# A change to a kernel

A Trainium2 kernel in raw Bass. Each change is traced through the code before it is run; then its result is given, and at the end why.

## The inputs

From the reference program:

~~~python
D_MODEL = 1024
BATCH = 1
SEQ = 256
DEPTH = 2
GRID_W = 64
ROPE_THETA = 10000.0
EPS = 1e-6
Q_BLOCK = 128
MLA_HEADS = 8
MLA_Q_LORA = 256
MLA_KV_LORA = 128
MLA_NOPE = 64
MLA_ROPE = 32
MLA_V = 64
MLA_QK = MLA_NOPE + MLA_ROPE
GQA_HEADS = 8
GQA_KV_HEADS = 2
GQA_HEAD_DIM = 64
POOL_WINDOWS = (2, 4, 8, 16)
POOL_GROUPS = 4
POOL_GROUP = 128
POOL_WIDTH = POOL_GROUPS * POOL_GROUP
N_BRANCH = 3
MLA_OUT = MLA_HEADS * MLA_V
GQA_OUT = GQA_HEADS * GQA_HEAD_DIM
D_FF = 2816
CONV_W = 3
IN_SIZES = (MLA_Q_LORA, MLA_KV_LORA, MLA_ROPE,
            GQA_HEADS * GQA_HEAD_DIM, GQA_KV_HEADS * GQA_HEAD_DIM, GQA_KV_HEADS * GQA_HEAD_DIM,
            POOL_WIDTH, N_BRANCH * D_MODEL)
IN_WIDTH = (MLA_Q_LORA + MLA_KV_LORA + MLA_ROPE
            + (GQA_HEADS + 2 * GQA_KV_HEADS) * GQA_HEAD_DIM
            + POOL_WIDTH + N_BRANCH * D_MODEL)
N_MIXERS = 4
HEAD_DIM = 64
N_HEADS = D_MODEL // HEAD_DIM
ROT_DIM = HEAD_DIM // 4
ROPE_THETA_2 = 500000.0
N_HEADS_DIL = 8
def setup_inputs(seed=0):
    out = dict(first_inputs(seed))
    for name, value in second_inputs(seed + 1).items():
        if name != "x":
            out[name + "_2"] = value
    return out
def setup_inputs(seed=0):
    import zlib
    import numpy as np
    out = dict(_drawn_inputs(seed))
    spreads = {}
    factors = {'mla_q_norm_g': 5.753,
     'mla_kv_norm_g': 3.21,
     'mla_q_head_g': 5.183,
     'mla_k_head_g': 4.9,
     'gqa_q_head_g': 5.758,
     'gqa_k_head_g': 5.49,
     'ffn_conv_b': 4.636,
     'g_ple_2': 30.18}
    for name, (base, spread) in spreads.items():
        noise = np.random.default_rng([zlib.crc32(name.encode()), seed]).standard_normal(out[name].shape)
        drawn = base * np.exp(spread * noise) if base else spread * noise
        out[name] = __import__('jax').numpy.asarray(drawn.astype(out[name].dtype))
    for name, factor in factors.items():
        out[name] = (out[name] * factor).astype(out[name].dtype)
    return out
~~~

## The kernel

This version passes the check below. Parts that the changes do not touch are left out, as marked.

~~~python
from contextlib import ExitStack
import numpy as np
import concourse.bass as bass
from concourse import mybir
F32 = mybir.dt.float32
F32R = mybir.dt.float32r
I32 = mybir.dt.int32
ALU = mybir.AluOpType
ACT = mybir.ActivationFunctionType
AXIS_X = mybir.AxisListType.X
P = 128
SEQ = 256
TT = SEQ // P
D = 1024
# ... lines 15 to 18 left out
MLA_QK = NOPE + ROPE
GQA_H, GQA_KV, HD = 8, 2, 64
# ... lines 21 to 29 left out
DIL_N = 2 * P + 2 * P
PLE = 256
GRID_W = 64
PANEL = 512
UNIT = 1024
# ... lines 35 to 44 left out
def panels_of(first, last, width=PANEL):
# ... lines 46 to 88 left out
SKEWED = 4
BY_HALVES = ("dil_out", "out")
def weight_units():
    units, loads, at = [], [], 0
    for name, layer, source, rows, panels in weight_plan():
        kts = rows // P
        own = []
        for n, panel in enumerate(panels):
# ... lines 97 to 100 left out
            for k0 in first + list(range(len(first), kts, step)):
                nk = 1 if k0 in first else min(step, kts - k0)
# ... lines 103 to 154 left out
def constants():
# ... lines 156 to 175 left out
    order, parts = dilated_order(), []
# ... lines 177 to 187 left out
KTS = {p[0]: p[3] // P for p in weight_plan()}
# ... lines 189 to 191 left out
STAGE_MIX, STAGE_FFN = (0, 2), (1, 3)
STAGE_SB, STAGE_DIL = 4, 7
STAGE_FF, STAGE_PLE = (5, 8), (6, 9)
# ... lines 195 to 228 left out
class Plan:
# ... lines 230 to 232 left out
        self.units, self.loads, self.total = weight_units()
# ... lines 234 to 250 left out
    def add(self, *step):
        self.steps.append(step)
    def after(self, units, what):
        self.due.append([units, what])
    def prefetch(self, n, last=None):
# ... lines 256 to 296 left out
        units = self.own_units(name, l)[:SKEWED]
# ... lines 298 to 336 left out
    def post_normed(self, g, name, l, units, into, take, extra, fill=None):
# ... lines 338 to 357 left out
        add = self.add
# ... lines 359 to 402 left out
    def first_pass(self, name, l):
        units = self.own_units(name, l)[-SKEWED:]
# ... lines 405 to 409 left out
    def mixing(self, l):
        g = STAGE_MIX[l]
        add = self.add
# ... lines 413 to 500 left out
        self.whole("out", l, None, SKEWED)
        units = self.first_pass("out", l)
# ... lines 503 to 509 left out
        turns, last = self.turns(g, 0), units[-1] + SKEWED
        self.cap = last - 2
# ... lines 512 to 515 left out
        self.cap = last - 1
# ... lines 517 to 522 left out
        self.cap = last
        self.late_low.add(last)
# ... lines 525 to 534 left out
        add("split_low", last)
        self.cap = last + 1
# ... lines 537 to 552 left out
    def stick_breaking(self):
        add, g, n_pairs = self.add, STAGE_SB, SB_H // 2
# ... lines 555 to 558 left out
        product = self.linear("sb_out", 0, None, SKEWED)
# ... lines 560 to 586 left out
    def second_ffn(self, l):
        add = self.add
# ... lines 589 to 594 left out
        self.whole("ff_out", l, self.y_panel(STAGE_PLE[l]), SKEWED + 1)
# ... lines 596 to 602 left out
            add("take_gate", l, panel)
            if l + 1 == DEPTH:
                add("store", panel)
            elif panel:
                self.half_done(STAGE_DIL, 1)
            else:
                self.after(2, lambda: self.half_done(STAGE_DIL, 0))
        self.post_normed(STAGE_PLE[l], "ff_out", l, self.first_pass("ff_out", l), "ple_gate", take_gate, (("keep", l),),
                         lambda: embed(1))
        if l + 1 < DEPTH:
            self.whole("ple_gate", l, take_gate)
            return
# ... lines 615 to 626 stand in the diff
        self.after(5, lambda: add("dil_scales"))
        def turn_late():
            if late:
                add("dil_turn", *late.pop())
        def take(panel):
            add("take_dt", panel // 2, panel % 2)
            turn_late()
            late.append((panel // 2, panel % 2))
        self.whole("dil_qk", 0, take)
        values = self.linear("dil_values", 0, lambda hp: add("take_dv", hp))
        product = self.own_units("dil_out", 0)
        next(values)
# ... lines 639 to 686 left out
        self.eng, self.own, self.n, self.met = eng, own, 0, {}
    def wait_ge(self, sem, value):
        if self.met.get(sem.name, 0) < value:
            self.met[sem.name] = value
            self.eng.wait_ge(sem, value)
# ... lines 692 to 707 left out
class Kernel:
# ... lines 709 to 711 left out
        self.units, self.loads = self.plan.units, self.plan.loads
        self.sems = {}
        self.memory()
    def sem(self, name):
        if name not in self.sems:
            self.sems[name] = self.ctx.enter_context(self.nc.semaphore(name))
        return self.sems[name]
    def at(self, *step):
        return self.plan.place[step]
    def panel_done(self, q, name, l, panel):
        q.wait_ge(self.sem("w_used"), self.plan.panel_end[name, l, panel])
# ... lines 723 to 727 left out
    def acc(self, name, panel, l=0):
# ... lines 729 to 731 left out
    def memory(self):
        sb = self.sb
        small = (("consts", N_HELD), ("stat", 320), ("minus_half", 32), ("cols", DEPTH * (N_FIRST_COLS + N_SECOND_COLS)),
                 ("rstd_row", SEQ), ("angles", 64), ("dil_tables", 4 * TT * DIL_ROT // 2))
        self.consts, self.stat, self.half, self.cols, self.r_row, self.angles, self.dil_tables = (
# ... lines 737 to 740 left out
        self.x = by_token(sb("residual", TT * D))
        self.junk = [sb(f"squares{i}", PANEL) for i in range(TT)]
        self.diag = self.junk[0][:, 0:TT * P]
        self.rows = sb("rows", D)
        self.raw = [sb(f"w_raw{i}", UNIT) for i in range(RAW_SLOTS)]
        self.wh = [sb(f"w_high{i}", UNIT, F32R) for i in range(SPLIT_SLOTS)]
        self.wl = [sb(f"w_low{i}", UNIT, F32R) for i in range(SPLIT_SLOTS)]
        first = by_part(sb("x_parts", 2 * DK * SEQ, F32R))
        self.scr = sb("scratch", 4 * UNIT)
        psum = self.ctx.enter_context(self.nc.psum_tensor("psum", [P, 8 * PANEL], F32))[:, :]
        self.bank = [psum[:, i * PANEL:(i + 1) * PANEL] for i in range(8)]
        self.slot = [psum[:, 2 * i * PANEL:2 * (i + 1) * PANEL] for i in range(4)]
        self.xn = self.y = by_token(self.scr[:, 0:TT * D])
        self.arriving = by_tile(self.scr[:, 0:DK * SEQ])
        self.mix, self.ffn, self.up_sums = [], [], []
        for l in range(DEPTH):
            self.mix.append(self.mixing_memory(l))
            with ExitStack() as ctx:
                self.ffn.append([by_tile(sb(f"ffn_{i}_{l}", FT * SEQ, F32R, ctx)) for i in ("high", "low")])
# ... lines 760 to 766 left out
        for l in range(DEPTH):
            with ExitStack() as ctx:
                a = [by_tile(sb(f"ff_{i}_{l}", D_FF_2 // P * SEQ, F32R, ctx)) for i in ("high", "low")]
                emb = by_tile(sb(f"ple_turned_{l}", PLE // P * SEQ, F32, ctx))
                e = [by_tile(sb(f"ple_{i}_{l}", 2 * SEQ, F32R, ctx)) for i in ("high", "low")]
                self.ff.append((a, emb, e, by_token(sb(f"ple_up_{l}", TT * D, F32, ctx))))
    def mixing_memory(self, l):
        m = {}
        with ExitStack() as ctx:
            sb = lambda name, floats, dt=F32: self.sb(f"{name}_{l}", floats, dt, ctx)
            m["gates"] = sb("gates", 3 * TT * D)
# ... lines 778 to 788 left out
            m["mixed"] = [by_tile(sb(f"mixed_{i}", DK * SEQ, F32R)) for i in ("high", "low")]
# ... lines 790 to 804 left out
    def stick_memory(self):
        with ExitStack() as ctx:
            sb = lambda name, floats, dt=F32: self.sb(name, floats, dt, ctx)
            self.sb_q, self.sb_k = by_tile(sb("sb_q", DK * SEQ)), by_tile(sb("sb_k", DK * SEQ))
            self.sb_v = by_token(sb("sb_v", TT * D))
            self.sb_out = [by_tile(sb(f"sb_out_{i}", DK * SEQ, F32R)) for i in ("high", "low")]
# ... lines 811 to 813 left out
            self.sb_fails = [[part(sb(f"sb_fail_{what}{i}", 2 * NZ, F32R)) for what in ("high", "low")] for i in range(2)]
# ... lines 815 to 817 left out
    def dilated_memory(self):
        with ExitStack() as ctx:
# ... lines 820 to 825 left out
            self.dil_out = [by_tile(sb(f"dil_out_{i}", 4 * SEQ, F32R)) for i in ("high", "low")]
# ... lines 827 to 838 left out
        at = DEPTH * N_FIRST_COLS + l * N_SECOND_COLS
# ... lines 840 to 849 left out
    def unit_view(self, held, u):
        return held[u["n"] % SPLIT_SLOTS][:, 0:u["w"] * u["nk"]]
# ... lines 852 to 860 left out
    def sync(self, eng):
        q = Queue(eng, None)
        dram, sem = self.dram, self.sem
# ... lines 864 to 869 left out
        for step in self.plan.steps:
# ... lines 871 to 903 left out
            elif kind == "load_positions":
                q.wait_ge(sem("w_used"), self.plan.panel_end["ffn_down", 1, 1])
# ... lines 906 to 911 left out
            elif kind == "load_ff":
                l, = key
                q.wait_ge(sem("y_added"), self.at("y_add", STAGE_FF[l], 1, 1))
                q.wait_ge(sem("w_used"), self.plan.panel_end["dil_out" if l else "sb_out", 0, 1])
# ... lines 916 to 918 left out
                              ).then_inc(sem("small_loaded"), 16)
            elif kind == "load_dil":
                q.wait_ge(sem("w_used"), self.plan.panel_end["ple_gate", 0, 1])
                q.wait_ge(sem("x_gated"), self.at("take_gate", 0, 1))
                eng.dma_start(self.rows, dram["second_rows"][1, 0].partition_broadcast(P)
                              ).then_inc(sem("gains_loaded"), 16)
                at = CONSTS["dil_add"][0]
                n = TT * (DIL_N + SEQ)
                eng.dma_start(self.dil_mask, dram["consts"][:, at:at + n]).then_inc(sem("masks_loaded"), 16)
            elif kind == "store":
                panel, = key
                q.wait_ge(sem("x_gated"), self.at("take_gate", DEPTH - 1, panel))
# ... lines 931 to 940 stand in the diff
        return to_order(out), got if len(got.shape) > 2 else in_order(got)
    def units_of(self, load):
        return max(u["n"] for u in self.units if u["load"] == load) + 1
    def operands(self, u):
        name, l = u["name"], u["layer"]
        if name in ("proj", "gates_early", "gates"):
            return self.features[STAGE_MIX[l]]
        if name == "up_q":
            return self.mix[l]["gqa_out"]
        if name == "up_kv":
            return [a[:, 2:3, :] for a in self.mix[l]["gqa_out"]]
        if name == "branch_gqa":
# ... lines 953 to 980 left out
    def operand_ready(self, q, u, k, t):
        name, l, sem, at = u["name"], u["layer"], self.sem, self.at
        if name in ("proj", "gates_early", "gates") and l == 0:
            q.wait_ge(sem("arrived_low"), k + 1)
        elif name in ("proj", "gates_early", "gates"):
            q.wait_ge(sem("features_low"), at("turn", STAGE_MIX[l], k // 2))
        elif name in ("up_q", "up_kv"):
            q.wait_ge(sem("lora_low"), at("lora", l, 1 if name == "up_kv" else 0))
        elif name in ("branch_gqa", "branch_mla"):
            q.wait_ge(sem("head_low"), at("head_out", l, (0 if name == "branch_gqa" else GQA_H // 2) + k // 2 * 2))
        elif name == "branch_pool":
            q.wait_ge(sem("pool_low"), at("pool_mix", l, k))
        elif name == "out":
            q.wait_ge(sem("merged_low"), at("merge", l, k // 2))
        elif name == "ffn_up":
            q.wait_ge(sem("tokens_low"), at("low_t", STAGE_FFN[l], t, k // 2))
        elif name == "ffn_down":
            q.wait_ge(sem("ffn_low"), at("ffn_split", l, k // 4))
        elif name in ("sb_in", "sb_values"):
            q.wait_ge(sem("features_low"), at("turn", STAGE_SB, k // 2))
        elif name == "sb_out":
            q.wait_ge(sem("sb_low"), at("sb_low", k))
        elif name in ("dil_qk", "dil_values"):
            q.wait_ge(sem("features_low"), at("turn", STAGE_DIL, k // 2))
        elif name == "dil_out":
            q.wait_ge(sem("dil_low"), at("dil_low", k))
        elif name == "ff_in":
            q.wait_ge(sem("tokens_low"), at("low_t", STAGE_FF[l], t, k // 2))
        elif name == "ff_out":
            q.wait_ge(sem("ff_low"), self.ff_panels(l, self.ff_panel(k)))
        elif name == "ple_up":
            q.wait_ge(sem("emb_low"), at("emb", l))
        elif name == "ple_gate":
            q.wait_ge(sem("tokens_low"), at("low_t", STAGE_PLE[l], t, k // 2))
    def tensor(self, eng):
        q = Queue(eng, None)
        sem, at, bank = self.sem, self.at, self.bank
        ident, ones = self.const("ident"), self.const("ones")
        free = {}
        def acquire(*banks):
            for b in banks:
                if b in free:
                    q.wait_ge(*free[b])
        def turn(out, src):
            return eng.transpose(out, src, ident)
        def turn_pairs(src, blocks, rows, banks, taken):
            for n in range(0, blocks, 2):
                b = banks[(n // 2) % len(banks)]
                acquire(b)
# ... lines 1030 to 1038 left out
        for step in self.plan.steps:
            kind, key = step[0], step[1:]
            if kind == "mm":
                u = self.units[key[0]]
                w, kts = u["w"], KTS[u["name"]]
                s = slot_of(u["name"], u["layer"], u["panel"])
                acc = self.slot[s]
                blocks = key[1:] or tuple(range(TT))
                high, low = self.operands(u)
                wh, wl = (self.unit_view(a, u).rearrange("p (k n) -> p k n", n=w) for a in (self.wh, self.wl))
# ... lines 1049 to 1051 left out
                if u["k0"] == 0 and len(blocks) == TT:
                    acquire(2 * s, 2 * s + 1)
                elif u["k0"] == 0:
                    acquire(2 * s + blocks[0])
                if by_feature and u["name"] in WIDE:
                    parts = self.wide_features(u)
                    for j in range(u["nk"]):
                        k = u["k0"] + j
                        self.operand_ready(q, u, k, blocks[-1])
                        for f in range(w // P):
                            eng.matmul(acc[:, f * PANEL:(f + 1) * PANEL], wh[:, j, f * P:(f + 1) * P],
                                       parts[:, k, :, :].rearrange("p s n -> p (s n)"), start=k == 0, stop=False,
                                       skip_group_check=True)
                    for j in range(u["nk"]):
                        k = u["k0"] + j
                        for f in range(w // P):
# ... lines 1068 to 1073 stand in the diff
                    self.operand_ready(q, u, k, blocks[-1])
                    end = k == kts - 1
                    if by_feature:
                        for f in range(w // P):
                            cut = slice(f * P, (f + 1) * P)
                            o = acc[:, f * SEQ:(f + 1) * SEQ]
                            eng.matmul(o, wh[:, j, cut], high[:, k, :], start=k == 0 and f % 2 == 0, stop=False,
                                       skip_group_check=True)
                            eng.matmul(o, wh[:, j, cut], low[:, k, :], start=False, stop=False, skip_group_check=True)
                            d = eng.matmul(o, wl[:, j, cut], high[:, k, :], start=False, stop=end,
                                           skip_group_check=True)
                    else:
                        for t in blocks:
                            cut = slice(t * P, (t + 1) * P)
                            o = acc[:, t * PANEL:t * PANEL + w]
                            eng.matmul(o, high[:, k, cut], wh[:, j, :], start=k == 0, stop=False,
                                       skip_group_check=True)
                            eng.matmul(o, high[:, k, cut], wl[:, j, :], start=False, stop=False,
                                       skip_group_check=True)
                            d = eng.matmul(o, low[:, k, cut], wh[:, j, :], start=False, stop=end,
                                           skip_group_check=True)
                if blocks[-1]:
                    d.then_inc(sem("w_used"), 1)
# ... lines 1097 to 1106 left out
            elif step in self.turned_panels():
# ... lines 1108 to 1112 left out
                acquire(2 * s, 2 * s + 1)
# ... lines 1114 to 1124 left out
            elif kind == "turn":
# ... lines 1126 to 1128 left out
                acquire(b)
# ... lines 1130 to 1135 left out
            elif kind == "turn_t":
# ... lines 1137 to 1143 left out
                acquire(b)
# ... lines 1145 to 1152 left out
            elif kind == "row":
                q.wait_ge(sem("consts_loaded"), 32)
                acquire(7)
# ... lines 1156 to 1161 left out
            elif kind == "lora":
# ... lines 1163 to 1166 left out
                acquire(b)
# ... lines 1168 to 1184 left out
            elif kind in ("mla_turn_k", "mla_turn_q"):
# ... lines 1186 to 1189 left out
                acquire(b)
# ... lines 1191 to 1196 left out
            elif kind == "scores":
# ... lines 1198 to 1212 left out
                for i in range(2):
                    acquire(4 + i)
# ... lines 1215 to 1219 left out
            elif kind == "p_turn":
                l, n = key
                for i in range(2):
                    prob = self.mix[l]["prob"][n % 2][i]
                    q.wait_ge(sem("p_normed"), 2 * (at("p_norm", l, n) - 1) + i + 1)
                    acquire(6 + i)
# ... lines 1226 to 1231 left out
            elif kind == "av":
# ... lines 1233 to 1235 left out
                for pair in (n, n + 1):
                    c = slice((pair - n) * SEQ, (pair - n + 1) * SEQ)
                    for kt in range(TT):
                        for i in range(2):
# ... lines 1240 to 1244 left out
                            d = eng.matmul(bank[6][HD * i:HD * i + HD, c], val,
                                           m["probt"][pair % 2][i][:, kt * SEQ:(kt + 1) * SEQ],
                                           start=kt == 0, stop=kt == TT - 1, skip_group_check=True)
                d.then_inc(sem("headed"), 1)
                free[6] = (sem("head_low"), at("head_out", l, n))
            elif kind == "pool_mix":
# ... lines 1251 to 1254 left out
                acquire(b)
# ... lines 1256 to 1258 left out
            elif kind == "merge":
# ... lines 1260 to 1262 left out
                acquire(b)
# ... lines 1264 to 1273 left out
            elif kind == "sb_a":
# ... lines 1275 to 1278 left out
                acquire(2 * b, 2 * b + 1)
                q.wait_ge(sem("sb_consts_ready"), 1)
                mask = self.sb_tri[:, 3:4, :].to_broadcast([P, 2, P])
                for i in range(2):
                    own = z[:, i, :].rearrange("p (c n) -> p c n", n=P)[:, 0:3:2, :]
                    eng.matmul(own, self.sb_tri[:, 2, :], mask, start=True, stop=False, skip_group_check=True)
                for i in range(2):
                    rows = slice(HD * i, HD * i + HD)
                    eng.matmul(z[:, i, 0:SEQ], self.sb_k[rows, j, 0:P], self.sb_q[rows, j, :], start=False, stop=True,
                               skip_group_check=True)
                    d = eng.matmul(z[:, i, SEQ:NZ], self.sb_k[rows, j, P:SEQ], self.sb_q[rows, j, P:SEQ], start=False,
                                   stop=True, skip_group_check=True)
                d.then_inc(sem("z_ready"), 1)
            elif kind == "sb_c":
# ... lines 1293 to 1295 left out
                for part, fail in enumerate(self.sb_fails[j % 2]):
                    q.wait_ge(sem(("fail_high_ready", "fail_low_ready")[part]), at("sb_b", j))
                    for i in range(2):
                        eng.matmul(z[:, i, 0:NZ], self.sb_tri[:, 0, :], fail[:, i, :], start=False, stop=True,
                                   skip_group_check=True)
                        d = eng.matmul(z[:, i, P:SEQ], self.sb_tri[:, 1, :], fail[:, i, SEQ:NZ], start=False, stop=True,
                                       skip_group_check=True)
                d.then_inc(sem("later_summed"), 1)
                free[2 * b] = free[2 * b + 1] = (sem("logit_ready"), at(*step))
            elif kind == "sb_d":
# ... lines 1306 to 1310 left out
                for i in range(2):
                    h = 2 * j + i
                    o = bank[b][HD * i:HD * i + HD, :]
                    eng.matmul(o[:, 0:SEQ], self.sb_v[:, 0, HD * h:HD * h + HD], w[:, i, 0:SEQ], start=True, stop=True,
                               skip_group_check=True)
# ... lines 1316 to 1325 left out
            elif kind == "dil_scales":
                order = self.dil_mask[:, TT * DIL_N:].rearrange("p (b n) -> p b n", b=TT)
# ... lines 1328 to 1360 left out
            elif kind == "dil_av":
# ... lines 1362 to 1369 left out
                blocks = [(0, 0), (0, 1), (1, t), (2, t)]
# ... lines 1371 to 1387 left out
        kind, key = step[0], step[1:]
# ... lines 1389 to 1406 left out
    def scalar(self, eng):
        q = Queue(eng, self.sem("act_step"))
        sem, at, bank, act = self.sem, self.at, self.bank, eng.activation
        r = [self.stat[:, 4 + t:5 + t] for t in range(TT)]
        def copy_pair(step, banks, rows, out, n, done, scale=1.0):
            q.wait_ge(sem("pair_turned"), self.plan.pair_end[step] - self.plan.pairs(step) + n + 1)
            b = banks[n % len(banks)]
            act(out[0:rows, 2 * n:2 * n + 2, :], bank[b][0:rows, :].rearrange("p (k s) -> p k s", k=2), ACT.Copy,
                scale=scale).then_inc(sem(done), 1)
        def split_high(out, got, done, scale=1.0):
            act(out, got, ACT.Copy, scale=scale).then_inc(sem(done), 1)
# ... lines 1418 to 1420 left out
        for step in self.plan.steps:
            kind, key = step[0], step[1:]
            if kind == "split":
# ... lines 1424 to 1427 left out
                if u["n"] >= SPLIT_SLOTS:
                    q.wait_ge(sem("w_used"), u["n"] - SPLIT_SLOTS + 1)
                act(self.unit_view(self.wh, u), raw, ACT.Copy).then_inc(sem("w_high"), 1)
            elif kind == "constants":
                q.wait_ge(sem("consts_loaded"), 32)
            elif kind == "arrive":
                k, = key
                q.wait_ge(sem(f"x_arrived{k // 2}"), 16)
                act(self.features[STAGE_MIX[0]][0][:, k, :], self.arriving[:, k, :], ACT.Copy,
                    scale=self.gain(STAGE_MIX[0])[:, k:k + 1]).then_inc(sem("arrived_high"), 1)
            elif kind == "turn":
# ... lines 1439 to 1441 left out
                for i in range(2):
                    k = 2 * j + i
                    out, got = self.tokens_of(g, self.features[g][0][:, k, :], bank[b][:, i * SEQ:(i + 1) * SEQ])
                    d = act(out, got, ACT.Copy, scale=gain[:, k:k + 1])
                d.then_inc(sem("features_high"), 1)
            elif kind == "turn_t":
# ... lines 1448 to 1451 left out
                for i in range(2):
                    k = 2 * part + i
                    d = act(self.features[g][0][:, k, t * P:(t + 1) * P], bank[b][:, i * P:(i + 1) * P], ACT.Copy,
                            scale=gain[:, k:k + 1])
                d.then_inc(sem("tokens_high"), 1)
            elif kind == "square_t":
# ... lines 1458 to 1461 left out
                act(self.junk[0], self.x[:, t, half * PANEL:(half + 1) * PANEL], ACT.Square,
                    accum_out=self.stat[:, 2 * half + t:2 * half + t + 1]).then_inc(sem("tokens_squared"), 1)
# ... lines 1464 to 1471 left out
            elif kind == "xn_t":
                g, t = key
                q.wait_ge(sem("tokens_r_ready"), at("rstd_t", g, t))
                act(self.xn[:, t, 0:PANEL], self.x[:, t, 0:PANEL], ACT.Copy, scale=r[t]).then_inc(sem("xn_first"), 1)
# ... lines 1476 to 1478 left out
            elif kind == "take_c":
# ... lines 1480 to 1483 left out
                for t in range(TT):
                    d = act(self.mix[l]["c"][:, t], a[:, t, 0:N_LORA + ROPE], ACT.Copy, scale=r[t])
                d.then_inc(sem("c_taken"), 1)
            elif kind == "take_gq":
                l, = key
                self.panel_done(q, "proj", l, 1)
                a = self.acc("proj", 1).rearrange("p (t h d) -> p t h d", t=TT, d=HD)
                for t in range(TT):
                    d = act(self.mix[l]["gqk"][:, t, 0:GQA_H, :], a[:, t], ACT.Copy, scale=r[t])
                d.then_inc(sem("gq_taken"), 1)
            elif kind == "take_gkv":
# ... lines 1495 to 1497 left out
                a = by_token(self.acc("proj", 2))
                for t in range(TT):
                    act(m["gqk"][:, t, GQA_H:, :], a[:, t, 0:n_k].rearrange("p (h d) -> p h d", d=HD), ACT.Copy,
                        scale=r[t])
                for t in range(TT):
                    d = act(m["gv"][:, t], a[:, t, n_k:2 * n_k], ACT.Copy, scale=r[t])
                d.then_inc(sem("gkv_taken"), 1)
            elif kind == "lora":
# ... lines 1506 to 1509 left out
                for i, k in enumerate((2,) if j else (0, 1)):
                    d = act(self.mix[l]["gqa_out"][0][:, k, :], bank[6 + j][:, i * SEQ:(i + 1) * SEQ], ACT.Copy,
                            scale=gain[:, k:k + 1])
# ... lines 1513 to 1525 left out
            elif kind == "mla_turn_q":
                l, p = key
                q.wait_ge(sem("m_q_turned"), at(*step))
                act(self.mix[l]["qk"][0:MLA_QK, 2 * p:2 * p + 2, :],
                    bank[5 if p else 4][0:MLA_QK, :].rearrange("p (k s) -> p k s", k=2), ACT.Copy,
                    scale=self.first_col(l, "q_head_g")[0:MLA_QK, :]).then_inc(sem("m_q_taken"), 1)
            elif kind == "take_mq":
# ... lines 1533 to 1536 left out
                act(flat[:, :, panel * PANEL:panel * PANEL + w], by_token(self.acc("up_q", panel))[:, :, 0:w],
                    ACT.Copy).then_inc(sem("mq_taken"), 1)
            elif kind == "take_mkv":
# ... lines 1540 to 1542 left out
                a = self.acc("up_kv", panel).rearrange("p (t h d) -> p t h d", t=TT, d=NOPE + MLA_V)
# ... lines 1544 to 1546 left out
            elif kind == "p_exp":
# ... lines 1548 to 1550 left out
                for i in range(2):
                    st, prob = self.head_stat(n, i), self.mix[l]["prob"][n % 2][i]
                    q.wait_ge(sem("max_ready"), 2 * (at("scores", l, n) - 1) + i + 1)
                    for t in range(TT):
                        c = slice(t * SEQ, (t + 1) * SEQ)
                        d = act(prob[:, c], bank[4 + i][:, c], ACT.Exp, bias=st[:, 2 + t:3 + t], scale=-1.0,
# ... lines 1557 to 1570 left out
            elif kind == "gate_sigmoid":
                l, b, i = key
                part = self.gate(l, b, i)
                q.wait_ge(sem("gates_taken"), at("take_gates", l, 5))
                act(part, part, ACT.Sigmoid).then_inc(sem("gate_ready"), 1)
# ... lines 1576 to 1584 left out
            elif kind == "conv_join":
# ... lines 1586 to 1589 left out
                act(self.up_sums[l][panel % 2], self.wide_parts(self.acc("ffn_up", panel))[1], ACT.Copy
                    ).then_inc(sem("low_copied"), 1)
            elif kind == "conv":
# ... lines 1593 to 1602 left out
                for f, ft in enumerate(fts):
                    d = act(o[:, f, :], up[:, f, :], ACT.Identity, scale=conv_w[:, 2 * FT + ft:2 * FT + ft + 1],
# ... lines 1605 to 1607 left out
            elif kind == "ffn_mult":
                l, pair = key
                n = min(PANEL, D_FF - pair * PANEL) * TT
                gate = self.conv_part(pair, 0)[:, 0:n]
                q.wait_ge(sem("conv_done"), at("conv", l, up_end(pair)))
                act(gate, gate, ACT.Silu).then_inc(sem("silu_done"), 1)
# ... lines 1614 to 1619 left out
            elif kind == "take_qk":
# ... lines 1621 to 1623 left out
                act(out, self.wide_parts(self.acc("sb_in", panel))[1], ACT.Copy).then_inc(sem("low_copied"), 1)
            elif kind == "take_v":
                panel, = key
                self.panel_done(q, "sb_values", 0, panel)
                a = by_token(self.acc("sb_values", panel))
                for t in range(TT):
                    d = act(self.sb_v[:, t, panel * PANEL:(panel + 1) * PANEL], a[:, t], ACT.Copy, scale=r[t])
# ... lines 1631 to 1637 left out
            elif kind == "sb_a":
# ... lines 1639 to 1646 left out
                q.step(act(soft, soft, ACT.Exp, scale=-1.0))
# ... lines 1648 to 1664 left out
            elif kind == "y_square":
# ... lines 1666 to 1670 left out
                act(self.junk[t], by_token(self.acc(name, panel, l))[:, t], ACT.Square,
                    accum_out=self.stat[:, 8 + 2 * panel + t:9 + 2 * panel + t]).then_inc(sem("y_squared"), 1)
            elif kind == "panel_tokens":
                l, = key
                self.panel_done(q, "ffn_up", l, 0)
                act(self.panel_tokens("ffn_up"), self.acc("ffn_up", 0), ACT.Copy).then_inc(sem("panel_taken"), 1)
# ... lines 1677 to 1685 left out
            elif kind == "take_ff":
# ... lines 1687 to 1691 left out
                act(by_tile(sq), self.wide_parts(self.acc("ff_in", panel, l))[1], ACT.Copy).then_inc(sem("low_copied"), 1)
# ... lines 1693 to 1704 left out
            elif kind == "take_up":
                l, panel = key
                self.panel_done(q, "ple_up", l, panel)
                act(self.ff[l][3][:, :, panel * PANEL:(panel + 1) * PANEL], by_token(self.acc("ple_up", panel, l)), ACT.Copy
                    ).then_inc(sem("up_taken"), 1)
            elif kind == "take_gate":
                l, panel = key
                self.panel_done(q, "ple_gate", l, panel)
                q.wait_ge(sem("r_kept"), at("keep", l))
                a = by_token(self.acc("ple_gate", panel, l))
                gate = by_token(self.scr[:, panel * UNIT:(panel + 1) * UNIT])
                q.wait_ge(sem("y_added"), at("y_add", STAGE_PLE[l], 1, 1))
                for t in range(TT):
                    act(gate[:, t, :], a[:, t, :], ACT.Sigmoid, scale=self.stat[:, 14 + t:15 + t]
                        ).then_inc(sem("gate_taken_half"), 1)
            elif kind == "last_gate":
# ... lines 1721 to 1726 stand in the diff
                act(gate[:, t, c], a[:, t, c], ACT.Sigmoid, scale=self.stat[:, 14 + t:15 + t]
                    ).then_inc(sem("last_sigmoid"), 1)
            elif kind == "take_dv":
                hp, = key
                self.panel_done(q, "dil_values", 0, hp)
                a = by_token(self.acc("dil_values", hp))
                for t in range(TT):
                    d = act(self.dil_v[:, :, t, hp * P:(hp + 1) * P],
                            a[:, t, 0:len(DIL) * P].rearrange("p (g n) -> p g n", g=len(DIL)), ACT.Copy,
                            scale=self.stat[:, 310 + t:311 + t])
                d.then_inc(sem("dv_taken"), 1)
            elif kind == "dil_scales":
                s = self.stat
                q.wait_ge(sem("dil_ordered"), 1)
                q.step(act(s[:, 310:312], bank[7][:, 0:TT], ACT.Copy))
                q.step(act(s[:, 312:314], bank[7][:, 0:TT], ACT.Copy, scale=HD ** -0.5))
                q.settle()
                act(s[:, 314:316], s[:, 312:314], ACT.Copy).then_inc(sem("dil_scaled"), 1)
            elif kind == "take_dt":
# ... lines 1746 to 1751 left out
                a = self.acc("dil_qk", panel).rearrange("p (t h d) -> p t h d", t=TT, d=HD)
                s = 310 if what else 312
                for t in range(TT):
                    d = act(self.dil_tok[what][:, t], a[:, t], ACT.Copy, scale=self.stat[:, s + t:s + t + 1])
# ... lines 1756 to 1759 left out
            elif kind == "dil_exp":
                u, = key
                st = self.stat[:, 128 + 16 * (u % 3):136 + 16 * (u % 3)]
                for i in range(2):
                    prob = self.dil_prob[u % 3][:, i * DIL_N:(i + 1) * DIL_N]
                    q.wait_ge(sem("dil_maxed"), 2 * (at(*step) - 1) + i + 1)
                    act(prob, prob, ACT.Exp, bias=st[:, i:i + 1], scale=-1.0, accum_out=st[:, 2 + i:3 + i]
# ... lines 1767 to 1777 left out
    def head_stat(self, n, i):
        at = 128 + 32 * (n % 2) + 16 * i
        return self.stat[:, at:at + 16]
    def head_stats(self, n):
        at = 128 + 32 * (n % 2)
        return self.stat[:, at:at + 32].rearrange("p (i n) -> p i n", i=2)
    def gate(self, l, b, panel):
        at = (2 * b + panel) * UNIT
        return self.mix[l]["gates"][:, at:at + UNIT]
    def merged(self, l, panel):
        return self.gate(l, 1, panel)
    def last_columns(self, half):
        return slice(half * PANEL // 2, (half + 1) * PANEL // 2)
    def conv_part(self, pair, value):
        at = (pair % 2) * 2 * UNIT + value * UNIT
# ... lines 1793 to 1800 left out
        at = 2 * (panel % 2) * UNIT
# ... lines 1802 to 1812 left out
        pair, value, half = UP_PANELS[panel]
# ... lines 1814 to 1816 left out
        at = value * FT + 4 * pair + 2 * half
# ... lines 1818 to 1820 left out
    def vector(self, eng):
        q = Queue(eng, self.sem("dve_step"))
        sem, at, bank = self.sem, self.at, self.bank
        tt, ts, stt, red = eng.tensor_tensor, eng.tensor_scalar, eng.scalar_tensor_tensor, eng.tensor_reduce
        def copy_pair(step, banks, rows, out, n, done, scale=1.0):
            q.wait_ge(sem("pair_turned"), self.plan.pair_end[step] - self.plan.pairs(step) + n + 1)
            b = banks[n % len(banks)]
            ts(out[0:rows, 2 * n:2 * n + 2, :], bank[b][0:rows, :].rearrange("p (k s) -> p k s", k=2), scale, None,
               ALU.mult).then_inc(sem(done), 1)
        def split_low(out, got, high, done, scale=1.0):
            stt(out, got, scale, high, ALU.mult, ALU.subtract).then_inc(sem(done), 1)
        def head_scale(tile, heads, width, l, summed):
# ... lines 1833 to 1837 left out
            red(self.stat[:, 16:16 + n].rearrange("p (t h) -> p t h", t=TT), sq, AXIS_X, ALU.add
                ).then_inc(sem(summed), 1)
        def rotate(tile, heads, rot, tables, outs, done):
# ... lines 1841 to 1850 left out
            for n, out in enumerate(outs):
                q.step(tt(out[:, :, :, 0:h], tmp[0], tmp[1], ALU.subtract))
                last = tt(out[:, :, :, h:rot], tmp[2], tmp[3], ALU.add)
                if n + 1 < len(outs):
                    q.step(last)
            last.then_inc(sem(done), 1)
        q.step(eng.memset(self.junk[1], 0.0))
        q.wait_ge(sem("first_loaded"), 16)
        for step in self.plan.steps:
            kind, key = step[0], step[1:]
            if kind == "split_low" or kind == "split" and key[0] not in self.plan.late_low:
                u = self.units[key[0]]
                size = u["w"] * u["nk"]
                raw = self.raw[u["load"] % RAW_SLOTS][:, u["from"]:u["from"] + size]
                q.wait_ge(sem("w_high"), u["n"] + 1)
                tt(self.unit_view(self.wl, u), raw, self.unit_view(self.wh, u), ALU.subtract
# ... lines 1867 to 1869 left out
            elif kind == "arrive":
                k, = key
                high, low = self.features[STAGE_MIX[0]]
                q.wait_ge(sem("arrived_high"), k + 1)
                stt(low[:, k, :], self.arriving[:, k, :], self.gain(STAGE_MIX[0])[:, k:k + 1], high[:, k, :], ALU.mult,
                    ALU.subtract).then_inc(sem("arrived_low"), 1)
            elif kind == "turn":
# ... lines 1877 to 1879 left out
                for i in range(2):
                    k = 2 * j + i
                    low, got = self.tokens_of(g, self.features[g][1][:, k, :], bank[b][:, i * SEQ:(i + 1) * SEQ])
                    high, _ = self.tokens_of(g, self.features[g][0][:, k, :], got)
                    d = stt(low, got, gain[:, k:k + 1], high, ALU.mult, ALU.subtract)
                d.then_inc(sem("features_low"), 1)
            elif kind == "square":
# ... lines 1887 to 1890 left out
                else:
                    q.wait_ge(sem("w_used"), 1)
                c = slice(half * PANEL, (half + 1) * PANEL)
                eng.tensor_tensor_reduce(self.junk[1], self.x[:, 1, c], self.x[:, 1, c], 1.0, 0.0, ALU.mult, ALU.add,
                                         self.stat[:, 2 * half + 1:2 * half + 2]).then_inc(sem("squared_odd"), 1)
            elif kind == "rstd":
                g, = key
                s = self.stat
# ... lines 1899 to 1901 left out
                stt(s[:, 2:4], s[:, 2:4], 1.0 / D, s[:, 0:2], ALU.mult, ALU.add).then_inc(sem("mean_whole"), 1)
            elif kind == "low_t":
                g, t, part = key
                b, gain = token_bank(g, t, part), self.gain(g)
                high, low = self.features[g]
                c = slice(t * P, (t + 1) * P)
                q.wait_ge(sem("tokens_high"), at("turn_t", g, t, part))
                for i in range(2):
                    k = 2 * part + i
                    d = stt(low[:, k, c], bank[b][:, i * P:(i + 1) * P], gain[:, k:k + 1], high[:, k, c], ALU.mult,
                            ALU.subtract)
                d.then_inc(sem("tokens_low"), 1)
            elif kind == "residual_t":
# ... lines 1915 to 1918 left out
                a = by_token(self.acc("out", panel))
                tt(self.x[:, t, c], self.x[:, t, c], a[:, t], ALU.add).then_inc(sem("tokens_added"), 1)
            elif kind == "rstd_t":
                g, t = key
                s = self.stat
                q.wait_ge(sem("tokens_squared"), at("square_t", g, t, 1))
                q.wait_ge(sem("tokens_mean_ready"), at("mean_t", g, t))
                stt(s[:, 2 + t:3 + t], s[:, 2 + t:3 + t], 1.0 / D, s[:, t:t + 1], ALU.mult, ALU.add
                    ).then_inc(sem("tokens_mean_whole"), 1)
            elif kind == "xn_t":
                g, t = key
                q.wait_ge(sem("tokens_r_ready"), at("rstd_t", g, t))
                ts(self.xn[:, t, PANEL:D], self.x[:, t, PANEL:D], self.stat[:, 4 + t:5 + t], None, ALU.mult
                   ).then_inc(sem("xn_second"), 1)
            elif kind == "diag":
                g = key[0]
                q.wait_ge(sem("r_ready"), at("rstd", g))
                for t in range(TT):
                    d = ts(self.diag[:, t * P:(t + 1) * P], self.const("ident"), self.stat[:, 4 + t:5 + t], None,
# ... lines 1938 to 1951 left out
            elif kind == "c_norm_a":
                l, = key
                c = self.mix[l]["c"]
                sq, st = by_token(self.scr[:, 0:TT * N_LORA]), self.stat[:, 300:304]
# ... lines 1956 to 1961 left out
            elif kind == "c_norm_b":
                l, = key
                c, rr = self.mix[l]["c"], self.stat[:, 304:308]
# ... lines 1965 to 1969 left out
            elif kind == "lora":
# ... lines 1971 to 1973 left out
                high, low = self.mix[l]["gqa_out"]
# ... lines 1975 to 2042 left out
            elif kind == "take_gates":
# ... lines 2044 to 2048 left out
                gate, acc = by_token(self.gate(l, b, i)), by_token(self.acc(name, p))
# ... lines 2050 to 2071 left out
            elif kind == "head_out":
                l, n = key
                high, low = self.mix[l]["gqa_out" if n < GQA_H // 2 else "mla_out"]
# ... lines 2075 to 2077 left out
            elif kind == "pool_mix":
                l, n = key
                high, low = self.features[STAGE_MIX[l]]
# ... lines 2081 to 2083 left out
            elif kind == "gated":
                l, b, panel = key
                name, _ = self.taken_panel(step)
                gate, total = (by_token(a) for a in (self.gate(l, b, panel), self.merged(l, panel)))
                acc = by_token(self.acc(name, panel))
# ... lines 2089 to 2100 left out
            elif kind == "merge":
                l, i = key
                high, low = self.mix[l]["mixed"]
                ks = slice(2 * i, 2 * i + 2)
                q.wait_ge(sem("merged_high"), at(*step))
                tt(low[:, ks, :], by_tile(bank[4 + i]), high[:, ks, :], ALU.subtract).then_inc(sem("merged_low"), 1)
# ... lines 2107 to 2115 left out
            elif kind == "conv_join":
# ... lines 2117 to 2119 left out
                tt(up, self.wide_parts(self.acc("ffn_up", panel))[0], up, ALU.add).then_inc(sem("joined"), 1)
# ... lines 2121 to 2142 left out
            elif kind == "ffn_mult":
                l, pair = key
                n = min(PANEL, D_FF - pair * PANEL) * TT
                gate, val = self.conv_part(pair, 0)[:, 0:n], self.conv_part(pair, 1)[:, 0:n]
                q.wait_ge(sem("silu_done"), at(*step))
                q.wait_ge(sem("conv_done"), at("conv", l, up_end(pair)))
                tt(gate, gate, val, ALU.mult).then_inc(sem("ffn_multiplied"), 1)
            elif kind == "ffn_split":
# ... lines 2151 to 2153 left out
                high, low = self.ffn[l]
# ... lines 2155 to 2168 left out
            elif kind == "sb_b":
# ... lines 2170 to 2172 left out
                high, low = self.sb_fails[j % 2]
# ... lines 2174 to 2180 left out
                tt(low, fail, high, ALU.subtract).then_inc(sem("fail_low_ready"), 1)
# ... lines 2182 to 2199 left out
            elif kind == "y_gain":
# ... lines 2201 to 2203 left out
                order = [STAGE_FF[0], STAGE_PLE[0], STAGE_FF[1], STAGE_PLE[1]]
                q.wait_ge(sem("gains_loaded"), 16 * (order.index(g) + 1))
# ... lines 2206 to 2214 left out
            elif kind == "ff_tokens":
                l, = key
                a, acc = by_token(self.ff_parts(0)[0]), by_token(self.acc("ff_in", 0, l))
# ... lines 2218 to 2225 left out
            elif kind == "take_ff" and key[1] == 0:
                l, panel = key
                high, low = self.ff[l][0]
# ... lines 2229 to 2241 left out
            elif kind == "ff_square":
# ... lines 2243 to 2245 left out
                high, low = self.ff[l][0]
                tt(low[:, ks, :], by_tile(sq), high[:, ks, :], ALU.subtract).then_inc(sem("ff_low"), 1)
            elif kind == "emb":
                l, = key
                high, low = self.ff[l][2]
                q.wait_ge(sem("emb_high"), at(*step))
                tt(low, self.ff[l][1], high, ALU.subtract).then_inc(sem("emb_low"), 1)
            elif kind == "take_gate":
                l, panel = key
                c = slice(panel * PANEL, (panel + 1) * PANEL)
                gate = by_token(self.scr[:, panel * UNIT:(panel + 1) * UNIT])
# ... lines 2257 to 2263 left out
            elif kind == "last_gate":
                t, half = key
                l, c = DEPTH - 1, self.last_columns(half)
                gate, x = by_token(self.scr[:, UNIT:2 * UNIT])[:, t, c], self.x[:, t, PANEL:D][:, c]
                q.wait_ge(sem("up_taken"), at("take_up", l, 1))
                q.wait_ge(sem("last_sigmoid"), at(*step))
                q.step(tt(gate, gate, self.ff[l][3][:, t, PANEL:D][:, c], ALU.mult))
                q.settle()
                tt(x, x, gate, ALU.add).then_inc(sem("last_gated"), 1)
# ... lines 2273 to 2309 left out
            elif kind == "dil_low":
                j, = key
                q.wait_ge(sem("dil_high"), at("dil_split", j))
                high, low = (in_order(a[:, j, :]) for a in self.dil_out)
                split_low(low, to_order(bank[7][:, 0:SEQ]), high, "dil_low")
    def wide_parts(self, acc):
        acc = by_part(acc)
# ... lines 2317 to 2319 left out
        before = {"ffn_up": l * up, "sb_in": DEPTH * up + 1, "ff_in": DEPTH * up + 8 + 14 * l}
# ... lines 2321 to 2361 left out
    def gpsimd(self, eng):
        q = Queue(eng, self.sem("pool_step"))
        sem, at = self.sem, self.at
# ... lines 2365 to 2372 left out
        for step in self.plan.steps:
            kind, key = step[0], step[1:]
            if kind == "mean":
# ... lines 2376 to 2378 left out
                ts(s[:, 0:2], s[:, 0:2], 1.0 / D, EPS, ALU.mult, ALU.add).then_inc(sem("mean_ready"), 1)
            elif kind == "mean_t":
                g, t = key
                q.wait_ge(sem("tokens_squared"), at("square_t", g, t, 0))
                ts(s[:, t:t + 1], s[:, t:t + 1], 1.0 / D, EPS, ALU.mult, ALU.add).then_inc(sem("tokens_mean_ready"), 1)
# ... lines 2384 to 2390 left out
            elif kind == "y_mean":
                g, t = key
                q.wait_ge(sem("y_squared"), at("y_square", g, t, 0))
                ts(s[:, 8 + t:9 + t], s[:, 8 + t:9 + t], 1.0 / D, EPS, ALU.mult, ALU.add).then_inc(sem("y_mean_ready"), 1)
# ... lines 2395 to 2404 left out
            elif kind == "pads":
                l, = key
                pp = self.mix[l]["pp"]
                if l:
                    q.wait_ge(sem("w_used"), self.plan.panel_end["ffn_down", l - 1, 1])
# ... lines 2410 to 2429 left out
    def window_sums(self, q, eng, l):
# ... lines 2431 to 2435 left out
        for n in range(1, POOL_G):
            d = 2 ** (n - 1)
            lo, hi = 2 * d, pw - 2 * d + 1
            last = tmp[(n - 1) % 2]
# ... lines 2440 to 2477 left out
    units, loads, total = weight_units()
# ... lines 2479 to 2482 left out
    for n, (at, size) in enumerate(loads):
# ... lines 2484 to 2512 left out
def kernel(**inputs):
# ... lines 2514 to 2522 left out
    got = run_bass_kernel_spmd(nc, [{"in_" + n: a for n, a in arrays.items()}], core_ids=[0]).results[0]["out"]
    return np.asarray(got).reshape(1, SEQ, D)
~~~

## The check

Each version is built for the chip and then run in the instruction-level simulator with its race detector on. The run must end, and the outputs must be finite and agree with the reference within bounds. A version can fail by a data race, a semaphore race, a deadlock, NaN or inf, wrong values, a read of memory that it has not written, or a refusal by the build. The simulator fills memory that was never written with NaN and refuses most reads of bytes that still belong to an earlier tile. The race detector takes semaphore waits and drains, with what follows from them, as order. Queue order serves between TensorE's matmuls and transposes, except in the row-tile case below; on another engine it does not order a compute instruction's write after an earlier compute instruction's read, whatever the distance. It also counts as data races, when nothing orders them, two engines on one PSUM bank and 32-partition quadrant, reads included; two matmuls from different row tiles of one tiling mode into one bank and quadrant; and two Pool instructions in which different Q7 cores both read or both write the same 16 partitions, the cores being counted from each operand's start partition. A wait on an engine's compute instruction covers its earlier compute instructions. Most reads of SBUF or PSUM bytes last written under another tensor's name are refused, padding included.

## Change 1, to the kernel above

~~~diff
--- before.py
+++ after.py
@@ -615,12 +615,14 @@
         units = self.first_pass("ple_gate", l)
         add("last_gate", 0, 0)
         add("last_gate", 0, 1)
-        add("last_store", 0)
+        add("last_store", 0, 0)
+        add("last_store", 0, 1)
         self.second_pass(units, {})
         self.panel_end["ple_gate", l, 1] = self.n_used
         add("last_gate", 1, 0)
+        add("last_store", 1, 0)
         add("last_gate", 1, 1)
-        add("last_store", 1)
+        add("last_store", 1, 1)
     def dilated(self):
         add, late = self.add, []
         add("load_dil")
@@ -931,10 +933,11 @@
                 c = slice(panel * PANEL, (panel + 1) * PANEL)
                 eng.dma_start(out[:, :, c], self.x[:, :, c]).then_inc(sem("out_stored"), 16)
             elif kind == "last_store":
-                t, = key
-                q.wait_ge(sem("last_gated"), self.at("last_gate", t, 1))
-                eng.dma_start(out[:, t, PANEL:D], self.x[:, t, PANEL:D]).then_inc(sem("out_stored"), 16)
-        q.wait_ge(sem("out_stored"), 48)
+                t, half = key
+                c = self.last_columns(half)
+                q.wait_ge(sem("last_gated"), self.at("last_gate", t, half))
+                eng.dma_start(out[:, t, PANEL:D][:, c], self.x[:, t, PANEL:D][:, c]).then_inc(sem("out_stored"), 16)
+        q.wait_ge(sem("out_stored"), 80)
     def tokens_of(self, g, out, got):
         if g != STAGE_DIL:
             return out, got
@@ -1068,6 +1071,19 @@
                             d = eng.matmul(acc[:, f * PANEL:f * PANEL + SEQ], wl[:, j, f * P:(f + 1) * P],
                                            high[:, k, :], start=False, stop=k == kts - 1, skip_group_check=True)
                     d.then_inc(sem("w_used"), 1)
+                    continue
+                if u["n"] == len(self.units) - 1 and blocks == (1,):
+                    for half in range(2):
+                        c = self.last_columns(half)
+                        o = acc[:, PANEL:2 * PANEL][:, c]
+                        for j in range(u["nk"]):
+                            k = u["k0"] + j
+                            self.operand_ready(q, u, k, 1)
+                            eng.matmul(o, high[:, k, P:SEQ], wh[:, j, c], start=False, stop=False, skip_group_check=True)
+                            eng.matmul(o, high[:, k, P:SEQ], wl[:, j, c], start=False, stop=False, skip_group_check=True)
+                            d = eng.matmul(o, low[:, k, P:SEQ], wh[:, j, c], start=False, stop=k == kts - 1,
+                                           skip_group_check=True)
+                        d.then_inc(sem("w_used"), 1)
                     continue
                 for j in range(u["nk"]):
                     k = u["k0"] + j
@@ -1721,6 +1737,8 @@
                 t, half = key
                 l, c = DEPTH - 1, self.last_columns(half)
                 self.tokens_done(q, "ple_gate", l, 1, t)
+                if (t, half) == (1, 1):
+                    q.wait_ge(sem("w_used"), len(self.units) + 1)
                 q.wait_ge(sem("r_kept"), at("keep", l))
                 a = by_token(self.acc("ple_gate", 1, l))
                 gate = by_token(self.scr[:, UNIT:2 * UNIT])
~~~

### Trace

1. The diff, hunk by hunk.
- Plan: `last_store` gains a `half` key; four stores replace two, and `last_store 1,0` stands between `last_gate 1,0` and `last_gate 1,1`.
- Sync: each store moves 256 columns `c` of `self.x[:, t, PANEL:D]`, waits on `last_gated` at `at("last_gate", t, half)`; the final `out_stored` wait goes from 48 to 80.
- Tensor: the last unit with `blocks == (1,)` is split by output columns of `acc[:, PANEL:2 * PANEL]`; `w_used` is incremented once per half.
- Scalar: `last_gate 1,1` gains a wait `w_used >= len(self.units) + 1`.

2. Store counts. In the last layer `take_gate` adds `add("store", panel)`. The old 48 is 16 × 3: two `last_store` DMAs plus one `store`, for panel 0, panel 1 being handled by `last_gate`. The new count is one `store` plus four `last_store`, 16 × 5 = 80. The final wait asks for the full total, so only all five completions meet it.

3. Store waits. The vector engine increments `last_gated` once per `last_gate` step, on `tt(x, x, gate, ALU.add)`. The old waits `at("last_gate", t, 1)` match values 2 and 4 in the order (0,0), (0,1), (1,0), (1,1). The new waits are 1, 2, 3, 4. `last_columns(0)` is 0:256 and `last_columns(1)` is 256:512. Store (1,0) reads `x[:, 1, 512:768]` after value 3, while the vector step (1,1) writes `x[:, 1, 768:1024]`. These SBUF bytes are disjoint, and the four DRAM destinations are disjoint too. Each store reads only what its waited instruction wrote.

4. Does the new tensor branch run? `first_pass` takes `self.own_units(name, l)[-SKEWED:]`, the last four units of `ple_gate` in the last layer, and `second_pass(units, {})` follows the `last_gate 0,*` steps. The general code has `blocks = key[1:] or tuple(range(TT))` and increments `w_used` only `if blocks[-1]`. So block 0 runs in the first pass without `w_used`, and block 1 runs in the second pass with it. The body of `weight_plan` and `second_pass` is left out. The last stage of the plan is this `ple_gate`, so its last unit with block 1 meets the condition.

5. Accumulation. `ple_gate` has `kts` = 1024/128 = 8. A unit holds `UNIT` = 1024 floats at `w` = 512, so `nk` is at most 2, and the last unit has `k0` of 6 or 7. Since `k0` is not 0, the old code also had `start=False` here. Half 0 issues three matmuls per k into columns 0:256, half 1 the same into 256:512. Each column gets the same products in the same order as before. No new matmul clears the written bits, which the k = 0 matmul set for all 512 columns, so the sums are unchanged.

6. Operand legality. `high[:, k, P:SEQ]` equals the old `cut` for t = 1. `wh[:, j, c]` is a contiguous 256-wide float32r slice, the width already used as moving operand in `high[:, k, :]`. The output of 256 fp32 lies inside one bank. `operand_ready(q, u, k, 1)` is the same wait as the old `blocks[-1]`, and the `wh`/`wl` waits precede the branch unchanged.

7. The `w_used` count. Let N = `len(self.units)`. The wait `u["n"] - SPLIT_SLOTS + 1` shows that unit n raises `w_used` to n + 1, so the old final value was N, reached by the last matmul of the last unit. Now half 0 raises it to N and half 1 to N + 1. The plan's `self.panel_end["ple_gate", l, 1] = self.n_used` is untouched and still counts N. The new wait for N + 1 can be met, so there is no hang. Both increments sit on TensorE matmuls, which complete in program order, so each value has a single source.

8. What does the scalar step (1,0) wait for? It runs `self.tokens_done(q, "ple_gate", l, 1, t)`, whose body is left out. The printed lines show the only signals for block 1: the new branch ends in `continue` and increments `w_used` alone, and the passing version signalled block 1 through `w_used` alone under `if blocks[-1]`. The highest value a passing wait could name was N. So step (1,0) proceeds after half 0's last matmul, and no printed line makes it wait for N + 1; the added wait is guarded by `(t, half) == (1, 1)`.

9. Banks. `self.slot[i]` spans `2 * i * PANEL` to `2 * (i + 1) * PANEL`, and `PANEL` = 512 fp32 is one 2 KiB bank. `acc[:, PANEL:2 * PANEL]` is therefore exactly bank 2s + 1. Both halves live in it, on all 128 partitions, so on all four quadrants.

10. Is the read of half 0 ordered against the writes of half 1? The scalar read is `act(gate[:, t, c], a[:, t, c], ACT.Sigmoid, ...)` with t = 1 and c = 0:256, released at `w_used` = N. TensorE continues at once with half 1: `operand_ready` repeats values already met, so `Queue.wait_ge` emits nothing. `acquire` is called only when `u["k0"] == 0`. Nothing makes half 1's three to six matmuls wait for `last_sigmoid`, and nothing makes the activation wait for them. The Trainium skill, "PSUM — Partial Sum Buffer", states that two engines on one bank and quadrant collide even at disjoint columns, and that guards must go by bank and quadrant rather than by address. The check counts this as a data race. The pair is unordered by construction, on every schedule.

11. Remaining places. Step (1,1) waits for N + 1, which covers all writes to the bank before its read of 256:512. Steps (0,*) read bank 2s while block 1 writes bank 2s + 1, different banks, as before. The vector `last_gate` touches only SBUF (`gate`, `x`, `self.ff[l][3]`). A wait for N on `w_used` no longer covers the last reads of `wh`, `wl`, `high` and `low`, but no later unit or step rewrites them. No tensor is added, so space is unchanged.

12. Weighing. Counts, values, operands and stores hold. The one fault is the ScalarE read of bank 2s + 1 in `last_gate 1,0`, unordered against TensorE's half 1 matmuls into the same bank and quadrants. The forecast is a data race reported as a PSUM bank conflict.

Verdict before the run: it fails with a data race (chance of passing: 4 in 100).

### Result

The version failed with a data race.

~~~text
PsumBankConflict: PSUM bank conflict (core 0): Activation READ(psum) and the earlier PE WRITE(psum) both use PSUM bank 5, partitions 0-31, and nothing orders them: the earlier instruction is PE instruction #7451 and engine Activation is only synchronized with PE instructions through #7445.
Prior Instruction I-9512 :  PE Matmult out=[dt.float32@psum_set+2816:[[4096, 128], [1, 256]]] in=[dt.float32r@w_high1_set+768:[[1024, 128], [1, 256]], dt.float32r@x_parts_next_set+3968:[[4096, 128], [1, 128]]] start_tensor_calc=False stop_tensor_calc=True tile_size=(128, 128) tile_position=(0, 0)  update:S[w_used]++1
Current Instruction I-12201 : ACT Activation wait:S[w_used]>=482 out=[dt.float32@scratch_set+1536:[[4096, 128], [1, 256]]] in=[dt.float32@psum_set+2560:[[4096, 128], [1, 256]], 0, dt.float32@stat_set+15:[[320, 128], [1, 1]], 0] func=ActivationFunctionType.Sigmoid  update:S[last_sigmoid]++1
~~~

## Trying a fix

Step 10 of the trace found this fault. PE #7451, I-9512, writes psum 2816 in bank 5; Activation I-12201 reads psum 2560 in the same bank after `w_used` >= 482, synchronized only through #7445. The halves need separate banks: half 1 can take block 0's bank once `last_sigmoid` releases it, preserving the overlap.

~~~diff
--- before.py
+++ after.py
@@ -1073,15 +1073,21 @@
                     d.then_inc(sem("w_used"), 1)
                     continue
-                if u["n"] == len(self.units) - 1 and blocks == (1,):
-                    for half in range(2):
+                if u["n"] >= len(self.units) - SKEWED and blocks == (1,):
+                    for half in range(2 if u["n"] == len(self.units) - 1 else 1):
                         c = self.last_columns(half)
-                        o = acc[:, PANEL:2 * PANEL][:, c]
-                        for j in range(u["nk"]):
-                            k = u["k0"] + j
-                            self.operand_ready(q, u, k, 1)
-                            eng.matmul(o, high[:, k, P:SEQ], wh[:, j, c], start=False, stop=False, skip_group_check=True)
-                            eng.matmul(o, high[:, k, P:SEQ], wl[:, j, c], start=False, stop=False, skip_group_check=True)
-                            d = eng.matmul(o, low[:, k, P:SEQ], wh[:, j, c], start=False, stop=k == kts - 1,
+                        o = acc[:, (1 - half) * PANEL:(2 - half) * PANEL][:, c]
+                        if half:
+                            q.wait_ge(sem("last_sigmoid"), at("last_gate", 0, 1))
+                        for v in self.units[-SKEWED:] if half else [u]:
+                            wh, wl = (self.unit_view(a, v).rearrange("p (k n) -> p k n", n=w) for a in (self.wh, self.wl))
+                            for j in range(v["nk"]):
+                                k = v["k0"] + j
+                                self.operand_ready(q, v, k, 1)
+                                eng.matmul(o, high[:, k, P:SEQ], wh[:, j, c], start=k == 0, stop=False,
                                            skip_group_check=True)
+                                eng.matmul(o, high[:, k, P:SEQ], wl[:, j, c], start=False, stop=False,
+                                           skip_group_check=True)
+                                d = eng.matmul(o, low[:, k, P:SEQ], wh[:, j, c], start=False, stop=k == kts - 1,
+                                               skip_group_check=True)
                         d.then_inc(sem("w_used"), 1)
                     continue
@@ -1743,5 +1749,5 @@
                 a = by_token(self.acc("ple_gate", 1, l))
                 gate = by_token(self.scr[:, UNIT:2 * UNIT])
-                act(gate[:, t, c], a[:, t, c], ACT.Sigmoid, scale=self.stat[:, 14 + t:15 + t]
+                act(gate[:, t, c], a[:, t * (1 - half), c], ACT.Sigmoid, scale=self.stat[:, 14 + t:15 + t]
                     ).then_inc(sem("last_sigmoid"), 1)
             elif kind == "take_dv":
~~~

Half 0 stays in bank 5. Half 1 accumulates all eight k in bank 4 after both block-0 sigmoids, and the last sigmoid reads it there after N + 1. No weight slot is rewritten, and the counts stay as they were. The risk is in left-out lines: the last four units must likely cover k 0 to 7, and the skipped tail must hold nothing for block 1. Both look likely, so a pass is expected. Chance of passing: 87 in 100.

The patched version passed the check.

The run confirms the checked orders and values; the patched version was not run on a chip. The patch cures the fault. The guess that the last four units hold k 0 to 7 fits the pass. Given up: half 1's 24 matmuls, not six, now follow half 0, behind a `last_sigmoid` wait. Alternatively `last_gate 1,0` could wait for N + 1, losing the overlap.

## Why change 1 failed

The deciding rule comes from the Trainium skill, "PSUM — Partial Sum Buffer": two engines on one bank and quadrant need ordering, even at disjoint columns. Before the change the same read was protected because the single `w_used` increment followed the last write to the bank.

A chip would be harmed when the accesses overlap (not run): that page reports `PSUM_COLLISION`, status 1004, and wrong data for colliding reads.

The trace in hindsight. Step 10 decided it, resting on step 7 (half 0 raises `w_used` to N) and step 9 (both halves in bank 2s + 1). Steps 4 and 8 rested on left-out lines (`weight_plan`, `second_pass`, `tokens_done`); the message settles both: the 256-column matmul with `update:S[w_used]++1` shows the branch ran, and the activation is released before half 1's matmuls. Step 5 left `nk` and `k0` open: the offset 768 = 512 + 256 in `w_high1` gives `nk` = 2, so `k0` = 6. The trace named no second fault, none showed in the run of the patched version, and that version keeps the stores and the 80 of step 2.

To carry over. When a matmul group is split by output columns so that an earlier increment releases a ScalarE or VectorE reader, check which PSUM bank and quadrant the remaining matmuls write: accesses at disjoint columns of the same bank and quadrant can still collide. Put the late part in another bank, make the reader wait for the last write, or make the late matmuls wait for the reader.
